# A change to a kernel

A Trainium2 kernel in raw Bass. Each change is traced through the code before it is run; then its result is given, and at the end why.

## The inputs

From the reference program:

~~~python
D_MODEL = 1024
BATCH = 1
SEQ = 256
DEPTH = 1
HEAD_DIM = 64
ROPE_THETA = 10000.0
EPS = 1e-6
NEG_INF = -1e30
DIL_GROUPS = ((128, 1), (512, 4), (2048, 16))
N_DIL_GROUPS = 3
DIL_HEADS_PER_GROUP = 4
DIL_HEADS = N_DIL_GROUPS * DIL_HEADS_PER_GROUP
DIL_WIDTH = DIL_HEADS * HEAD_DIM
DIL_OUT = DIL_HEADS_PER_GROUP * HEAD_DIM
DIFF_HEADS = D_MODEL // (2 * HEAD_DIM)
DIFF_QK_WIDTH = DIFF_HEADS * 2 * HEAD_DIM
DIFF_V_WIDTH = DIFF_HEADS * 2 * HEAD_DIM
DIFF_Q_BLOCK = 128
N_BRANCHES = 2
GATE_WIDTH = N_BRANCHES * D_MODEL
IN_WIDTH = 3 * DIL_WIDTH + 2 * DIFF_QK_WIDTH + DIFF_V_WIDTH + GATE_WIDTH
IN_SPLITS = (DIL_WIDTH, 2 * DIL_WIDTH, 3 * DIL_WIDTH,
             3 * DIL_WIDTH + DIFF_QK_WIDTH,
             3 * DIL_WIDTH + 2 * DIFF_QK_WIDTH,
             3 * DIL_WIDTH + 2 * DIFF_QK_WIDTH + DIFF_V_WIDTH)
PEER_HEADS = 8
PEER_N_KEYS = 128
PEER_N_EXPERTS = PEER_N_KEYS * PEER_N_KEYS
PEER_TOPK = 16
PEER_QUERY_DIM = 256
PEER_CHUNK = 128
CHUNK = 64
def setup_inputs(seed=0):
    out = dict(first_inputs(seed))
    for name, value in second_inputs(seed + 1).items():
        if name != "x":
            out[name + "_2"] = value
    return out
def setup_inputs(seed=0):
    import zlib
    import numpy as np
    out = dict(_drawn_inputs(seed))
    spreads = {}
    factors = {'norm1_g': 4.375,
     'b_gate': 6.56,
     'qn_a': 7.009,
     'kn_a': 8.0,
     'qn_b': 7.135,
     'kn_b': 8.0,
     'lam_q1': 2.89,
     'lam_q2': 8.0,
     'lam_k2': 4.349,
     'subln_g': 4.967,
     'norm2_g': 2.798,
     'hgrn_norm_2': 3.943,
     'xattn_norm_2': 7.337,
     'mem_norm_2': 3.67,
     'b_group_2': 23.988,
     'b_expert_2': 45.721,
     'final_norm_2': 8.021,
     'ffn_norm_2': 7.932}
    for name, (base, spread) in spreads.items():
        noise = np.random.default_rng([zlib.crc32(name.encode()), seed]).standard_normal(out[name].shape)
        drawn = base * np.exp(spread * noise) if base else spread * noise
        out[name] = __import__('jax').numpy.asarray(drawn.astype(out[name].dtype))
    for name, factor in factors.items():
        out[name] = (out[name] * factor).astype(out[name].dtype)
    return out
~~~

## The kernel

This version passes the check below. Parts that the changes do not touch are left out, as marked.

~~~python
import concourse.bass as bass
from concourse import mybir
from contextlib import ExitStack
import math
P = 128
S = 256
TT = S // P
D = 1024
DC = D // P
HD = 64
A_SLOTS, A_GROUPS = 4, 3
A_HEADS = A_SLOTS * A_GROUPS
# ... lines 13 to 15 left out
B_HEADS = 8
QK_W = 2 * A_W + 2 * D
GL_W = 2 * D
V_W = A_W + D
IN_W = QK_W + GL_W + V_W
# ... lines 21 to 30 left out
RH = 4
SEG = 64
LEVELS = 7
XH, XD = 4, 256
N_EXP, N_GRP, PER_GRP = 16, 4, 4
FE = 512
UW = 2048
NP = N_KEYS // 2
NB = NP // 2
NE = 8
GT = 8
GC = 32
ADA_GROUPS = 6 * D // UW
U_IN = ADA_GROUPS * DC
IN_BLOCKS = IN_W // 512
ADA_LATE = (ADA_GROUPS - 1) * DC
def in_at(k):
    return DC + k
U_PA = U_IN + 2 * IN_BLOCKS + 1
U_PB = U_PA + 1
U_WO = U_PB + 4
U_WQ = U_WO + 4
U_PEER = U_WQ + 8
# ... lines 54 to 59 left out
U_MOE = U_XO + 4
NU = U_MOE + 6 * N_EXP
EARLY, KEPT = 16, 6
WHOLE_0, WHOLE_1 = U_WQ + 2, U_PEER + EARLY
# ... lines 64 to 91 left out
def hybrid_block_then_mixer_memory_moe_kernel(nc, io):
    f32, f32r = mybir.dt.float32, mybir.dt.float32r
    i32, u32 = mybir.dt.int32, mybir.dt.uint32
    ALU, ACT, AX = mybir.AluOpType, mybir.ActivationFunctionType, mybir.AxisListType
    ctx = ExitStack()
    with ctx:
        def sb(name, shape, dt=f32):
            return ctx.enter_context(nc.sbuf_tensor(name, shape, dt))
        def sem(name):
            return ctx.enter_context(nc.semaphore(name))
        raw = sb("raw", [P, 2, UW])
        whi = sb("whi", [P, 2, UW], f32r)
        wlo = sb("wlo", [P, 2, UW], f32r)
        X = sb("X", [P, TT, D])
        H = sb("H", [P, TT, D])
        thi = sb("thi", [P, DC, S], f32r)
        tlo = sb("tlo", [P, DC, S], f32r)
        MOD = sb("MOD", [P, 6 * D])
# ... lines 110 to 117 left out
        with nc.sbuf_tensor("BIG", [P, 16384], f32) as big_tensor:
            BIG = big_tensor
        whi_b = sb("whi_b", [P, 2, UW], f32r)
        wlo_b = sb("wlo_b", [P, 2, UW], f32r)
        ps = ctx.enter_context(nc.psum_tensor("ps", [P, 8, 512], f32))
# ... lines 123 to 128 left out
        cT, siluc = col(DC), col(DC)
        sumsq, meansq, std, rstd = col(TT), col(TT), col(TT), col(TT)
        pos_i, pos = col(TT).bitcast(i32), col(TT)
        lam2, lam = col(2), col(1)
        a_max, a_nmax, a_sum, a_rec = col(2), col(2), col(2), col(2)
# ... lines 134 to 137 left out
        lb2, lb, omlb = col(2 * RH), col(RH), col(RH)
        warm = col(1)
        x_max, x_sum, x_rec = col(2), col(2), col(2)
        r_stat = col(8 * TT)
        big = BIG[:, :]
# ... lines 143 to 149 stand in the diff
        qk_gain = big[:, 15104:15360].rearrange("p (k d) -> p k d", k=4)
        subln = big[:, 15360:15488]
        inv_freq = big[:, 15488:15520]
        oa = big[:, 15520:15520 + TT * 256].rearrange("p (t n) -> p t n", t=TT)
        b_gate = mid[:, 4096:4096 + GL_W]
        gain = mid[:, 6144:7168]
# ... lines 156 to 161 stand in the diff
        sin = mid[:, 6272:6336].rearrange("p (t d) -> p t d", t=TT)
# ... lines 163 to 166 left out
        a_s = [big[:, i * 768:(i + 1) * 768] for i in range(2)]
        a_pT = [big[:, 1536 + i * 768:1536 + (i + 1) * 768] for i in range(2)]
        b_p = [big[:, IN_W + i * 512:IN_W + (i + 1) * 512] for i in range(2)]
        b_p2 = [big[:, IN_W + 1024 + i * 512:IN_W + 1536 + i * 512] for i in range(2)]
        b_pT = [big[:, IN_W + 2048 + i * 512:IN_W + 2560 + i * 512] for i in range(2)]
# ... lines 172 to 236 left out
        r_log = mid[:, 256:296].rearrange("p (t n) -> p t n", t=TT)
        r_prob = mid[:, 320:360].rearrange("p (t n) -> p t n", t=TT)
# ... lines 239 to 258 left out
        before = lup
# ... lines 260 to 268 left out
        raw_loaded = [sem("raw_loaded0"), sem("raw_loaded1")]
        unit_hi, unit_split, unit_used = sem("unit_hi"), sem("unit_split"), sem("unit_used")
# ... lines 271 to 275 left out
        dve_chain, act_chain = sem("dve_chain"), sem("act_chain")
# ... lines 277 to 288 stand in the diff
        qkT_done, qkT_even, qkT_odd = sem("qkT_done"), sem("qkT_even"), sem("qkT_odd")
        a_scored, a_masked, a_prob, a_tr, a_trT, a_pv, a_out = (
            sem("a_scored"), sem("a_masked"), sem("a_prob"), sem("a_tr"), sem("a_trT"), sem("a_pv"), sem("a_out"))
        b_scored, b_bias, b_prob, b_mix, b_tr, b_trT, b_pv, b_out = (
            sem("b_scored"), sem("b_bias"), sem("b_prob"), sem("b_mix"), sem("b_tr"), sem("b_trT"),
            sem("b_pv"), sem("b_out"))
# ... lines 295 to 297 left out
        oa_ready, ob_ready, g_full, g_free = sem("oa_ready"), sem("ob_ready"), sem("g_full"), sem("g_free")
# ... lines 299 to 306 stand in the diff
            sem("ro_copied"), sem("ro_sq"), sem("ro_ms"), sem("ro_std"))
        x_scored, x_bias, x_prob, x_norm, x_tr, x_trT, xo_full, xo_hi, xo_lo = (
# ... lines 309 to 315 stand in the diff
        m_loaded = [sem(f"m_loaded{i}") for i in range(RAW_RING)]
# ... lines 317 to 340 left out
        def ada_bank(g):
            return 0 if g == 2 else 4
# ... lines 343 to 350 left out
        def _(sp):
            stream = io["stream"]
            for k in range(2):
                sp.dma_start(raw[:, k, :], stream[k, :, :]).then_inc(raw_loaded[k], 16)
            def stream_units(first, last, whole):
                with sp.Fori(first // 2, last // 2) as i:
                    for k in range(2):
# ... lines 358 to 364 stand in the diff
                if u - 2 < WHOLE_1:
                    sp.wait_ge(unit_used, u - 2 - SPLIT_U + 1)
                else:
                    sp.wait_ge(unit_split, splits(u - 2) + 1)
                sp.dma_start(raw[:, u % 2, :], stream[apart.get(u, u), :, :]).then_inc(raw_loaded[u % 2], 16)
            stream_units(resume, U_MOE, WHOLE)
            def load(m, unit):
                if m >= RAW_RING:
                    sp.wait_ge(m_lo, halves_before(m - RAW_RING, 1) + 1)
                elif m >= 4:
                    sp.wait_ge(unit_split, splits(U_MOE) + m - 5)
                sp.dma_start(m_raw[m % RAW_RING], unit).then_inc(m_loaded[m % RAW_RING], 16)
            sp.wait_ge(rows_ready, ROWS[T_YB])
            for s in range(STEPS):
                if s == STEPS - PER_GRP:
                    sp.wait_ge(over_ready, 1)
                    over = sp.value_load(over_at[0:1, 0:1], min_val=0, max_val=6 * PER_GRP * (N_GRP - 1))
                def expert(e, k):
                    if e < N_EXP:
                        return stream[U_MOE + 6 * e + k, :, :]
                    at = over + (U_MOE + 6 * (e - N_EXP) + k)
# ... lines 386 to 393 left out
            for t in range(TT):
                sp.wait_ge(out_ready, t + 1)
                sp.dma_start(io["out"][t * P:(t + 1) * P, :], H[:, t, :]).then_inc(out_stored, 16)
# ... lines 397 to 463 left out
        def _(act):
# ... lines 465 to 470 left out
            def hi(u, off=0, at=None, at_off=None):
                s = u - SPLIT_U
                at, at_off = (u, off) if at is None else (at, at_off)
# ... lines 474 to 502 left out
            act.dma_start(ada_acc[0][0:1, :], io["b_ada"][0:UW].rearrange("(a n) -> a n", a=1)).then_inc(b_ada_loaded, 16)
# ... lines 504 to 509 left out
            nc.scalar.activation(siluc, cT, ACT.Silu).then_inc(siluc_ready, 1)
# ... lines 511 to 523 left out
            def in_out(b):
                w = 512 if b < IN_BLOCKS else 256
                for t in range(TT):
                    evac(2 * b + t, min(U_IN + 2 * b + 1, U_PA - 1), proj[:, t, 512 * b:512 * b + w], width=w)
# ... lines 528 to 531 left out
            in_block(4)
# ... lines 533 to 540 stand in the diff
            def squares(t):
# ... lines 542 to 564 left out
            for g in range(0, NQK // 4 * TT, 2):
                act.wait_ge(qkT_done, g + 1)
                t, b4 = g % TT, g // TT
                nc.scalar.activation(qkT[:, 4 * b4:4 * b4 + 4, t * P:(t + 1) * P],
                                     ps[:, 4 + g % 4, :].rearrange("p (b t) -> p b t", b=4), ACT.Copy).then_inc(qkT_even, 1)
# ... lines 570 to 574 left out
            for i in range(A_SLOTS * TT):
# ... lines 576 to 578 left out
                nc.scalar.activation(a_pT[i % 2], ps[:, 4:6, :].rearrange("p a n -> p (a n)")[:, 0:768], ACT.Copy
# ... lines 580 to 586 stand in the diff
                    act.wait_ge(b_tr, h - 1)
                for t in range(TT):
                    for m in range(2):
                        k = 4 * (h % 2) + 2 * m + t
                        nc.scalar.activation((b_p, b_p2)[m][h % 2][:, t * S:(t + 1) * S],
                                             ps[:, 2 * (h % 2) + m, t * S:(t + 1) * S], ACT.Exp,
                                             bias=b_max[:, k:k + 1], scale=HD ** -0.5,
# ... lines 594 to 601 left out
            act.wait_ge(b_out, B_HEADS)
            nc.scalar.activation(ob_sq, H[:, :, :].rearrange("p t n -> p (t n)"), ACT.Square).then_inc(ob_sqd, 1)
# ... lines 604 to 629 left out
            def early_act(i):
# ... lines 631 to 633 left out
                bank = 4 + i % 2 if i < NE else i % 2
# ... lines 635 to 646 left out
            for n in range(S // GT):
                c, k = n // (GC // GT), n % (GC // GT)
                act.wait_ge(g_full, n + 1)
                got = (ps[:, 4 + 2 * (n % 2):6 + 2 * (n % 2), :].rearrange("p a n -> p (a n)")
# ... lines 651 to 690 left out
                    hi(at_v(EARLY + k + 1), 4 * r)
# ... lines 692 to 699 stand in the diff
                evac(N_MT + u, U_MIX + u, mixT[:, 2 * u:2 * u + 2, :].rearrange("p b t -> p (b t)"))
            act.wait_ge(acc_free, N_MT + MIX_T)
            nc.scalar.activation(sig, hz, ACT.Sigmoid).then_inc(z_sig, 1)
            nc.scalar.activation(rk, hz, ACT.Sigmoid, scale=-1.0).then_inc(z_sig, 1)
            hi(U_MIX + MIX_T + 2)
            act.wait_ge(f_ready, 1)
            nc.scalar.activation(dec, sig, ACT.Ln).then_inc(f_log, 1)
# ... lines 707 to 714 left out
            nc.scalar.activation(conv_phi, conv_y, ACT.Copy).then_inc(conv_hi, 1)
# ... lines 716 to 723 left out
            for l in range(1, LEVELS + 2):
                act.wait_ge(lev_d, l)
                mark(nc.scalar.activation(lev_e[l % 2], lev_e[l % 2], ACT.Abs))
                settle()
                nc.scalar.activation(lev_e[l % 2], lev_e[l % 2], ACT.Exp, scale=-1.0).then_inc(lev_exp, 1)
# ... lines 729 to 758 left out
            for i in range(XH * TT):
# ... lines 760 to 763 left out
                nc.scalar.activation(x_pT[h % 2][:, :, t * P:(t + 1) * P],
                                     ps[:, 4 + i % 2, 0:S].rearrange("p (k t) -> p k t", k=TT),
                                     ACT.Copy).then_inc(x_trT, 1)
# ... lines 767 to 771 left out
            def m_high(m):
# ... lines 773 to 778 left out
                nc.scalar.activation(m_whi[m % W_RING], m_raw[m % RAW_RING], ACT.Copy).then_inc(m_hi, 2)
# ... lines 780 to 792 left out
            norm(5, X, acc_free, (N_XO + 3, N_XO + 4))
            for k in (0, 2):
                act.wait_ge(hf_tr, k + 1)
                nc.scalar.activation(hT[:, 4 * (k % 2):4 * (k % 2) + 4, k // 2 * P:(k // 2 + 1) * P],
# ... lines 797 to 804 stand in the diff
                    nc.scalar.activation(thi[:, 4 * q:4 * q + 4, b % 2 * P:(b % 2 + 1) * P],
                                         ps[:, 5 + q, :].rearrange("p (c t) -> p c t", c=4), ACT.Copy).then_inc(rows_hi, 1)
            def hidden_high(s):
                act.wait_ge(hid_tr, s + 1)
                nc.scalar.activation(phi[:, s % 2, :], ps[:, 2, :], ACT.Copy).then_inc(hid_hi, 1)
            def rows_out(b):
                act.wait_ge(m_used, 2 * (m_down(PER_GRP * (b + 1) - 1) + 2))
                for h in range(2):
                    nc.scalar.activation(y_rows[:, h * 512:(h + 1) * 512], ps[:, 3 + h, :], ACT.Copy).then_inc(y_copied, 1)
# ... lines 814 to 837 left out
        def _(dve):
# ... lines 839 to 879 left out
            def modulate(t, out_sem, scale, shift):
# ... lines 881 to 883 left out
                nc.vector.tensor_tensor(H[:, t, :], H[:, t, :], shift, ALU.add).then_inc(out_sem, 1)
            def root_mean(stat, width, ready, ms, rooted, count):
                dve.wait_ge(*ready)
                nc.vector.tensor_scalar(stat, stat, 1.0 / width, EPS, ALU.mult, ALU.add).then_inc(ms, 1)
                dve.wait_ge(rooted, count)
                mark(nc.vector.reciprocal(stat, stat))
                settle()
            nc.vector.memset(ada_acc[0], 0.0).then_inc(ada_zeroed, 1)
            nc.vector.memset(ones, 1.0).then_inc(ones_ready, 1)
            dve.wait_ge(siluc_ready, 1)
            dve.wait_ge(b_ada_loaded, 16)
# ... lines 895 to 924 stand in the diff
            norm(0, X, rows_ready, sc1, sh1, first_rows)
# ... lines 926 to 958 left out
            nc.vector.tensor_scalar(atmp, atmp, -1.0, math.pi / 2, ALU.mult, ALU.add).then_inc(angles_ready, 1)
# ... lines 960 to 966 stand in the diff
                mark(nc.vector.tensor_scalar(band, iota[:, :], pidx, float(t * P), ALU.subtract, ALU.subtract))
# ... lines 968 to 977 left out
            dve.wait_ge(sincos_ready, 2)
            hf32 = HD // 2
            for t in range(TT):
                for k in range(4):
                    g_lo, g_hi = qk_gain[:, k, 0:hf32], qk_gain[:, k, hf32:HD]
                    mark(nc.vector.tensor_tensor(rope_c[:, t, k, 0:hf32], cos[:, t, :], g_lo, ALU.mult))
                    mark(nc.vector.tensor_tensor(rope_c[:, t, k, hf32:HD], cos[:, t, :], g_hi, ALU.mult))
# ... lines 985 to 991 stand in the diff
            mark(nc.vector.tensor_scalar(subln, subln, 1.0 - LAM_INIT, None, ALU.mult))
            settle()
            kinds = ((0, 12), (12, 24), (24, 40), (40, 56))
            for t in range(TT):
                stat = qk_stat[:, t * QK_HEADS:(t + 1) * QK_HEADS]
                rows = proj[:, t, 0:QK_W].rearrange("p (h d) -> p h d", d=HD)
                rots = rot.rearrange("p (h d) -> p h d", d=HD)
                dve.wait_ge(qk_sq, t + 1)
                nc.vector.tensor_reduce(stat, rots, axis=AX.X, op=ALU.add).then_inc(qk_summed, 1)
# ... lines 1001 to 1013 left out
                for k, (a, b) in enumerate(kinds):
                    table = rope_c[:, t, k, :].unsqueeze(1).broadcast_to([P, b - a, HD])
                    mark(nc.vector.tensor_tensor(rows[:, a:b, :], rows[:, a:b, :], table, ALU.mult))
# ... lines 1017 to 1019 left out
                nc.vector.tensor_tensor(rows, rows, rots, ALU.add).then_inc(rope_done, 1)
                if t == 0:
# ... lines 1022 to 1027 stand in the diff
                t, b4 = g % TT, g // TT
                nc.vector.tensor_copy(qkT[:, 4 * b4:4 * b4 + 4, t * P:(t + 1) * P],
# ... lines 1030 to 1041 left out
            def a_inverse(i):
                b = i % 2
                dve.wait_ge(a_tr, i + 1)
                if i >= 2:
                    dve.wait_ge(a_out, i - 1)
                mark(nc.vector.reciprocal(a_rec[:, b:b + 1], a_sum[:, b:b + 1]))
            def a_rows(i):
# ... lines 1049 to 1055 stand in the diff
            a_mask(1)
            for i in range(n_a):
                a_inverse(i)
                ada_sum(DC + i)
                if i + 2 < n_a:
# ... lines 1061 to 1064 left out
            def b_maxima(h):
                b = h % 2
                dve.wait_ge(b_scored, h + 1)
                mark(nc.vector.tensor_reduce(b_max[:, 4 * b:4 * b + 4],
                                             ps[:, 2 * b:2 * b + 2, :].rearrange("p m (t n) -> p (m t) n", t=TT),
                                             axis=AX.X, op=ALU.max))
# ... lines 1071 to 1087 left out
                                                   r[:, t:t + 1], b_p2[b][:, t * S:(t + 1) * S],
                                                   ALU.mult, ALU.add).then_inc(b_mix, 1)
# ... lines 1090 to 1100 stand in the diff
                if h:
                    b_rows(h - 1)
                if h + 2 < B_HEADS:
                    b_maxima(h + 2)
# ... lines 1105 to 1111 stand in the diff
            root_mean(ob_stat, P, (dve_chain, chain[0]), ob_ms, ob_std, 1)
            obv = H[:, :, :].rearrange("p t (h d) -> p (t h) d", d=P)
            mark(nc.vector.tensor_tensor(obv, obv, ob_stat.unsqueeze(2).broadcast_to([P, TT * B_HEADS, P]), ALU.mult))
            settle()
            for t in range(TT):
                rows = obv[:, t * B_HEADS:(t + 1) * B_HEADS, :]
                nc.vector.tensor_tensor(rows, rows, subln.unsqueeze(1).broadcast_to([P, B_HEADS, P]),
                                        ALU.mult).then_inc(rows_ready, 1)
            def group(n, u, t, h, mul, out, first, last_sem, total=None):
                used(u)
                cols = slice(h * 512, (h + 1) * 512)
# ... lines 1123 to 1129 left out
                ins = nc.vector.tensor_tensor((out if total is None else total)[:, t, cols], out[:, t, cols], lin_tmp[n % 2],
                                              ALU.add)
                if last_sem is None:
# ... lines 1133 to 1139 stand in the diff
                t, h = n // 2, n % 2
                group(N_PA + n, U_PA, t, h, proj[:, t, GL0 + h * 512:GL0 + (h + 1) * 512], mixed, True, None)
# ... lines 1142 to 1147 stand in the diff
                lo(U_PB + 2 * b + 3)
            tr_low(T_MIXED)
            for b in range(2):
                lo(U_WO + 2 * b + 2)
                for t in range(TT):
                    group(N_WO + 2 * b + t, U_WO + 2 * b + 1, t, b, g1[:, b * 512:(b + 1) * 512], X, False,
# ... lines 1154 to 1179 left out
            for t in range(TT):
                v4 = top_v[t].rearrange("p (h s) k -> p h s k", s=2)
                settle()
                at = 0
# ... lines 1184 to 1257 left out
            def gated(i, off=0, place=None, buffers=None):
# ... lines 1259 to 1264 left out
                nc.vector.tensor_tensor(plo[:, i % 2, :], out, phi[:, i % 2, :].bitcast(f32),
                                        ALU.subtract).then_inc(w_lo, 1)
# ... lines 1267 to 1281 left out
            for first, count, place in ((EARLY + 2, NB - EARLY - 2, EARLY + 2), (NB, NP - NB, 0)):
                if first == NB:
                    dve.wait_ge(g_loaded, 32 * NB)
                with dve.Fori(0, count // 2) as r:
                    for k in range(2):
                        i = first + k
                        lo(at_u(i + 1), 4 * r)
# ... lines 1289 to 1294 stand in the diff
                if n % 2:
                    t = n // 2
                    settle()
                    nc.vector.tensor_tensor(X[:, t, :], X[:, t, :], mid[:, t * D:(t + 1) * D], ALU.add
# ... lines 1299 to 1311 left out
            for l in range(LEVELS):
                mark(nc.vector.tensor_scalar(lsh, lint, l, None, ALU.logical_shift_right))
                settle()
# ... lines 1315 to 1322 stand in the diff
            settle()
            mark(nc.vector.tensor_scalar(omlb, lb, -1.0, 1.0, ALU.mult, ALU.add))
# ... lines 1325 to 1327 left out
            dve.wait_ge(z_sig, 2)
# ... lines 1329 to 1335 left out
            last.then_inc(f_ready, 1)
# ... lines 1337 to 1398 left out
            def collect(l):
                dve.wait_ge(lev_full, l + 1)
                bank = 4 + 2 * (l % 2)
# ... lines 1402 to 1433 left out
            mark(nc.vector.tensor_reduce(rst, lev_q.rearrange("p b t -> p (b t)").rearrange("p (h d) -> p h d", d=P),
                                         axis=AX.X, op=ALU.add))
# ... lines 1436 to 1443 left out
            def residual(n0, u0, ahead):
                for b in range(2):
                    if 2 * b < ahead:
                        lo(u0 + 2 * b + 2)
                    for t in range(TT):
                        n = n0 + 2 * b + t
                        used(u0 + 2 * b + 1)
                        cols = slice(b * 512, (b + 1) * 512)
# ... lines 1452 to 1485 left out
            def m_low(m):
                dve.wait_ge(m_hi, 2 * (m + 1))
                nc.vector.tensor_tensor(m_wlo[m % W_RING], m_raw[m % RAW_RING], m_whi[m % W_RING].bitcast(f32),
                                        ALU.subtract).then_inc(m_lo, 2)
            def gate_low(m, x):
                half = slice(x * D, (x + 1) * D)
                for k in (m, m + 1):
                    dve.wait_ge(m_hi, halves_before(k, x) + 1)
                    nc.vector.tensor_tensor(m_wlo[k % W_RING][:, half], m_raw[k % RAW_RING][:, half],
                                            m_whi[k % W_RING][:, half].bitcast(f32), ALU.subtract).then_inc(m_lo, 1)
# ... lines 1496 to 1509 left out
            dve.wait_ge(r_full, 1)
            for t in range(TT):
                mark(nc.vector.tensor_tensor(r_log[:, t, :], ps[:, t, 0:20], r_bias, ALU.add))
            settle()
            NG5 = N_GRP + 1
            lv = r_log.rearrange("p t (g a) -> p (t g) a", a=4)
            pv5 = r_prob.rearrange("p t (g a) -> p (t g) a", a=4)
# ... lines 1517 to 1524 stand in the diff
            settle()
            mark(nc.vector.tensor_tensor(pv5, pv5, r_sum.unsqueeze(2).broadcast_to([P, TT * NG5, 4]), ALU.mult))
# ... lines 1527 to 1529 left out
            own = pv5.unsqueeze(3).broadcast_to([P, TT * NG5, 4, 4])
# ... lines 1531 to 1548 left out
            count = ps[:, 7, TT * N_GRP:(TT + 1) * N_GRP]
# ... lines 1550 to 1583 left out
            def gathered_low(b):
                for q in range(2):
                    dve.wait_ge(rows_hi, 2 * b + q + 1)
                    at = slice(b % 2 * P, (b % 2 + 1) * P)
# ... lines 1588 to 1603 left out
            def add_rows(b, t):
                for h in range(2):
                    cols = slice(h * 512, (h + 1) * 512)
# ... lines 1607 to 1651 left out
        def _(pe):
# ... lines 1653 to 1681 left out
            def block_rows(n, u, off=0, uoff=0, at=None, units=(0, 1), source=rows_of):
# ... lines 1683 to 1685 left out
                for k in units:
                    arrived((u if at is None else at) + k, uoff)
                    s = (u + k) % 2
                    for t in range(TT):
                        for c in range(4):
                            rows = slice(t * P, (t + 1) * P)
                            cols = slice(c * 512, (c + 1) * 512)
# ... lines 1693 to 1696 left out
            def block_T(out, u, uoff=0):
                arrived(u, uoff)
                s = u % 2
                for fb in range(2):
                    for c in range(DC):
                        cols = slice(c * 256 + fb * P, c * 256 + (fb + 1) * P)
# ... lines 1703 to 1711 left out
            def whole_T(out, u, quarters=range(4)):
                if 0 in quarters:
                    pe.wait_ge(raw_loaded[u % 2], 16 * (u // 2 + 1))
                for q in quarters:
                    fb = q // 2
                    for c in range(q % 2 * 4, q % 2 * 4 + 4):
                        cols = slice(c * 256 + fb * P, c * 256 + (fb + 1) * P)
                        last = nc.tensor.matmul(out[:, fb * S:(fb + 1) * S], raw[:, u % 2, cols], h2T[:, c, :],
# ... lines 1720 to 1733 stand in the diff
            for b in range(2):
                block_rows(2 * b, U_IN + 2 * b, at=in_at(2 * b))
# ... lines 1736 to 1738 left out
            u = U_PA - 1
            arrived(in_at(u - U_IN))
            for t in range(TT):
                n = N_PA - 2 + t
                free_bank(n)
                for c in range(DC):
                    rows = slice(t * P, (t + 1) * P)
                    cols = slice(c * 256, (c + 1) * 256)
# ... lines 1747 to 1763 left out
            def a_scores(i):
# ... lines 1765 to 1768 left out
                for k, g in enumerate(a_groups(t)):
                    hd = g * A_SLOTS + h
                    part = slice(HD * (hd % 2), HD * (hd % 2) + HD)
# ... lines 1772 to 1774 left out
            def a_transposes(i):
                b = i % 2
                pe.wait_ge(a_prob, i + 1)
                if i:
                    pe.wait_ge(a_trT, i)
                trp = ps[:, 4:6, :].rearrange("p a n -> p (a n)")
                for k in range(6):
                    last = nc.tensor.transpose(trp[:, k * P:(k + 1) * P], a_s[b][:, k * P:(k + 1) * P], ident[:, :])
                last.then_inc(a_tr, 1)
            def a_values(i):
                t, h, b = i // A_SLOTS, i % A_SLOTS, i % 2
                if i >= 2:
                    pe.wait_ge(a_out, i - 1)
# ... lines 1788 to 1827 stand in the diff
                if h >= 2:
                    pe.wait_ge(b_out, h - 1)
                elif h == 0:
                    pe.wait_ge(a_out, n_a)
# ... lines 1832 to 1857 stand in the diff
            arrived(U_PA)
            for n in range(4):
                t, h = n // 2, n % 2
                free_bank(N_PA + n)
                for c in range(2):
                    cols = slice(c * D + h * 512, c * D + (h + 1) * 512)
                    rows = slice(t * P, (t + 1) * P)
# ... lines 1865 to 1870 stand in the diff
                block_rows(N_PB + 2 * b, U_PB + 2 * b)
            transposes(T_MIXED, H)
# ... lines 1873 to 1875 left out
            transposes(T_H2, H)
# ... lines 1877 to 1930 left out
            def values_of(i, u, off=0, uoff=0):
                arrived(u, uoff)
                pe.wait_ge(w_lo, i + 1 + off)
                for j in range(2):
                    for t in range(TT):
                        for h in range(2):
                            rows = slice(j * S + t * P, j * S + (t + 1) * P)
                            cols = slice(j * D + h * 512, j * D + (h + 1) * 512)
# ... lines 1939 to 2182 left out
def kernel(**inputs):
# ... lines 2184 to 2208 left out
    for name, a in arrays.items():
        feeds[f"in_{name}_dram"] = np.ascontiguousarray(a)
        io[name] = nc.dram_tensor(f"in_{name}_dram", a.shape, _mybir.dt.from_np(a.dtype), kind="ExternalInput").ap()
    io["out"] = nc.dram_tensor("out_dram", (S, D), _mybir.dt.float32, kind="ExternalOutput").ap()
# ... lines 2213 to 2215 left out
~~~

## The check

Each version is built for the chip and then run in the instruction-level simulator with its race detector on. The run must end, and the outputs must be finite and agree with the reference within bounds. A version can fail by a data race, a semaphore race, a deadlock, NaN or inf, wrong values, a read of memory that it has not written, or a refusal by the build. The simulator fills memory that was never written with NaN and refuses most reads of bytes that still belong to an earlier tile.

## Change 1, to the kernel above

~~~diff
--- before.py
+++ after.py
@@ -143,7 +143,7 @@
         mid = MID[:, :]
         mod = MOD[:, :].rearrange("p (m d) -> p m d", m=6)
         sh1, sc1, g1, sh2, sc2, g2 = (mod[:, m, :] for m in range(6))
-        ada_acc = [big[:, 0:UW], H[:, :, :].rearrange("p t n -> p (t n)"), big[:, 0:UW]]
+        ada_acc = [big[:, 0:UW], H[:, 0, :], big[:, 0:D]]
         ones = big[:, 16128:16128 + P]
         proj = big[:, 0:TT * IN_W].rearrange("p (t n) -> p t n", t=TT)
         lam_vec = big[:, 14848:15104].rearrange("p (k d) -> p k d", k=4)
@@ -156,6 +156,7 @@
         masks = MOD[:, 0:1024]
         rope_c = MOD[:, 1024:1536].rearrange("p (t k d) -> p t k d", t=TT, k=4)
         rope_s = MOD[:, 1536:2048].rearrange("p (t k d) -> p t k d", t=TT, k=4)
+        silu_wide = MOD[:, 1024:2048].rearrange("p (c n) -> p c n", c=DC)
         rot = mid[:, 0:QK_W]
         ang = mid[:, 6144:6208].rearrange("p (t d) -> p t d", t=TT)
         cos = mid[:, 6208:6272].rearrange("p (t d) -> p t d", t=TT)
@@ -277,12 +278,13 @@
         siluc_ready, ones_ready = sem("siluc_ready"), sem("ones_ready")
         ada_zeroed, b_ada_loaded, b_ada_late = sem("ada_zeroed"), sem("b_ada_loaded"), sem("b_ada_late")
         b_gate_loaded = sem("b_gate_loaded")
-        ada_full, ada_free = sem("ada_full"), sem("ada_free")
+        ada_full, ada_free, ada_used = sem("ada_full"), sem("ada_free"), sem("ada_used")
+        silu_spread = sem("silu_spread")
         x_ready, norm_ss, norm_ms, norm_std = sem("x_ready"), sem("norm_ss"), sem("norm_ms"), sem("norm_std")
         rows_ready, tr_done, tr_hi, tr_lo = sem("rows_ready"), sem("tr_done"), sem("tr_hi"), sem("tr_lo")
         acc_free, keys_scored = sem("acc_free"), sem("keys_scored")
-        angles_ready, sincos_ready, lam_dots, lam_exp = (
-            sem("angles_ready"), sem("sincos_ready"), sem("lam_dots"), sem("lam_exp"))
+        angles_ready, sincos_ready, small_logs, small_exps = (
+            sem("angles_ready"), sem("sincos_ready"), sem("small_logs"), sem("small_exps"))
         qk_sq, qk_summed, qk_ms, qk_std, rope_done = (
             sem("qk_sq"), sem("qk_summed"), sem("qk_ms"), sem("qk_std"), sem("rope_done"))
         gate_biased, gate_ready = sem("gate_biased"), sem("gate_ready")
@@ -299,8 +301,8 @@
         g_spilled, g_loaded = [sem("g_spilled0"), sem("g_spilled1")], sem("g_loaded")
         h2_joined, s_spilled, s_loaded = sem("h2_joined"), [sem("s_spilled0"), sem("s_spilled1")], [sem(f"s_loaded{k}") for k in range(4)]
         gelu_done, w_done, w_hi, w_lo = sem("gelu_done"), sem("w_done"), sem("w_hi"), sem("w_lo")
-        lb_diff, lb_exp, z_sig, f_ready, f_log, lev_d, lev_exp, lev_qk, lev_full, lev_free = (
-            sem("lb_diff"), sem("lb_exp"), sem("z_sig"), sem("f_ready"), sem("f_log"), sem("lev_d"), sem("lev_exp"), sem("lev_qk"),
+        z_sig, f_ready, f_log, lev_d, lev_exp, lev_qk, lev_full, lev_free = (
+            sem("z_sig"), sem("f_ready"), sem("f_log"), sem("lev_d"), sem("lev_exp"), sem("lev_qk"),
             sem("lev_full"), sem("lev_free"))
         conv_ready, conv_hi, conv_lo, ro_full, ro_copied, ro_sq, ro_ms, ro_std = (
             sem("conv_ready"), sem("conv_hi"), sem("conv_lo"), sem("ro_full"),
@@ -309,7 +311,7 @@
             sem("x_scored"), sem("x_bias"), sem("x_prob"), sem("x_norm"), sem("x_tr"), sem("x_trT"),
             sem("xo_full"), sem("xo_hi"), sem("xo_lo"))
         hf_tr, hf_even, hf_odd = sem("hf_tr"), sem("hf_even"), sem("hf_odd")
-        r_full, r_ready, r_exp = sem("r_full"), sem("r_ready"), sem("r_exp")
+        r_full = sem("r_full")
         grp_ready, grp_counted, over_ready = sem("grp_ready"), sem("grp_counted"), sem("over_ready")
         diag_ready, dest_full, slots_ready, toks_ready = (
             sem("diag_ready"), sem("dest_full"), sem("slots_ready"), sem("toks_ready"))
@@ -358,7 +360,14 @@
                         sp.wait_ge(unit_split, 2 * i + (k - 1 - whole))
                         sp.dma_start(raw[:, k, :], stream[bass.ds(2 * i + k, 1), :, :].rearrange("a p n -> (a p) n")
                                      ).then_inc(raw_loaded[k], 16)
-            stream_units(2, WHOLE_0 + 2, 0)
+            late = U_PA - ADA_LATE
+            stream_units(2, late + 1, 0)
+            for u in range(late + 1, U_PA + 3):
+                sp.wait_ge(unit_split, u - 1)
+                if u - 2 >= late and u - 2 < U_PA:
+                    sp.wait_ge(ada_used, u - 1 - late)
+                sp.dma_start(raw[:, u % 2, :], stream[u, :, :]).then_inc(raw_loaded[u % 2], 16)
+            stream_units(U_PA + 3, WHOLE_0 + 2, 0)
             apart = {at_u(i): u_from(i) for i in range(NP)} | {at_v(i): v_from(i) for i in range(NP)}
             resume = U_PEER + 2 * EARLY + 2
             for u in range(WHOLE_0 + 2, resume):
@@ -533,8 +542,8 @@
             act.wait_ge(angles_ready, 1)
             nc.scalar.activation(sin, ang, ACT.Sin).then_inc(sincos_ready, 1)
             nc.scalar.activation(cos, atmp, ACT.Sin).then_inc(sincos_ready, 1)
-            act.wait_ge(lam_dots, 1)
-            nc.scalar.activation(lam2, lam2, ACT.Exp).then_inc(lam_exp, 1)
+            act.wait_ge(small_logs, 1)
+            nc.scalar.activation(lam2, lam2, ACT.Exp).then_inc(small_exps, 1)
             in_block(5)
             in_block(6)
             act.wait_ge(acc_free, 2 * (QK_W // 512))
@@ -580,7 +589,7 @@
                                      ).then_inc(a_trT, 1)
             def b_copy(h):
                 act.wait_ge(b_tr, h + 1)
-                nc.scalar.activation(b_pT[h % 2], ps[:, 4 + h % 2, :], ACT.Copy).then_inc(b_trT, 1)
+                nc.scalar.activation(b_pT[h % 2], ps[:, 4, :], ACT.Copy).then_inc(b_trT, 1)
             def b_exp(h):
                 act.wait_ge(b_bias, h + 1)
                 if h >= 2:
@@ -692,8 +701,8 @@
             hi(U_MIX + 1)
             norm(2, X, x_ready, (3, 4))
             tr_high(T_MIX)
-            act.wait_ge(lb_diff, 1)
-            nc.scalar.activation(lb, lb, ACT.Exp).then_inc(lb_exp, 1)
+            act.wait_ge(small_logs, 2)
+            nc.scalar.activation(lb, lb, ACT.Exp).then_inc(small_exps, 1)
             norm(3, mem, mem_loaded, (16, 16))
             for u in range(MIX_T):
                 hi(U_MIX + u + 2)
@@ -797,8 +806,8 @@
                                      ps[:, 4 + k, :].rearrange("p (c t) -> p c t", c=4), ACT.Copy).then_inc(hf_even, 1)
             m_high(2)
             m_high(3)
-            act.wait_ge(r_ready, 1)
-            nc.scalar.activation(r_prob, r_log, ACT.Exp).then_inc(r_exp, 1)
+            act.wait_ge(small_logs, 3)
+            nc.scalar.activation(r_prob, r_log, ACT.Exp).then_inc(small_exps, 1)
             def gathered_high(b):
                 for q in range(2):
                     act.wait_ge(rows_moved, 2 * b + q + 1)
@@ -895,30 +904,31 @@
             def ada_sum(u):
                 g, c = u // DC, u % DC
                 at = u if g == 0 else U_PA - ADA_LATE + u - DC
+                cols = slice(0 if g == 0 else D, UW)
                 dve.wait_ge(raw_loaded[at % 2], 16 * (at // 2 + 1))
                 if c:
                     dve.wait_ge(unit_split, at)
                 if g and c == 0:
-                    last = nc.vector.tensor_scalar(ada_acc[g], raw[:, at % 2, :], siluc[:, 0:1], None, ALU.mult)
+                    last = nc.vector.tensor_scalar(ada_acc[g], raw[:, at % 2, cols], siluc[:, 0:1], None, ALU.mult)
                 else:
-                    last = nc.vector.scalar_tensor_tensor(ada_acc[g], raw[:, at % 2, :], siluc[:, c:c + 1], ada_acc[g],
+                    last = nc.vector.scalar_tensor_tensor(ada_acc[g], raw[:, at % 2, cols], siluc[:, c:c + 1], ada_acc[g],
                                                           ALU.mult, ALU.add)
                 last.then_inc(unit_split, 1)
-            def ada_rows(g):
-                dve.wait_ge(ada_full, g + 1)
+            def ada_rows():
+                dve.wait_ge(ada_full, 1)
                 for m in range(4):
-                    row = 4 * g + m
-                    plus = 1.0 if row // 2 in (1, 4) else 0.0
-                    got, out = ps[:, ada_bank(g) + m, :], MOD[:, row * 512:(row + 1) * 512]
-                    if g == 0:
-                        last = nc.vector.tensor_scalar(out, got, plus, None, ALU.add)
-                    else:
-                        last = nc.vector.scalar_tensor_tensor(out, got, plus, out, ALU.add, ALU.add)
-                    last.then_inc(ada_free, 1)
+                    nc.vector.tensor_scalar(MOD[:, m * 512:(m + 1) * 512], ps[:, 4 + m, :], 1.0 if m // 2 else 0.0, None,
+                                            ALU.add).then_inc(ada_free, 1)
+            def ada_out(m, ready, count):
+                dve.wait_ge(ready, count)
+                for k in range(2):
+                    out = mod[:, m, k * 512:(k + 1) * 512]
+                    nc.vector.scalar_tensor_tensor(out, ps[:, 6 + k, :], 1.0 if m == 4 else 0.0, out, ALU.add, ALU.add
+                                                   ).then_inc(ada_free, 1)
             def first_rows():
                 for u in range(3, DC):
                     ada_sum(u)
-                ada_rows(0)
+                ada_rows()
                 dve.wait_ge(ada_free, 4)
             for u in range(3):
                 ada_sum(u)
@@ -960,7 +970,7 @@
             lam_prod = mid[:, 6912:7040].rearrange("p (a d) -> p a d", a=2)
             mark(nc.vector.tensor_tensor(lam_prod, lam_vec[:, 0:4:2, :], lam_vec[:, 1:4:2, :], ALU.mult))
             settle()
-            nc.vector.tensor_reduce(lam2, lam_prod, axis=AX.X, op=ALU.add).then_inc(lam_dots, 1)
+            nc.vector.tensor_reduce(lam2, lam_prod, axis=AX.X, op=ALU.add).then_inc(small_logs, 1)
             in_block(5)
             for t, at in ((0, 0), (1, 768)):
                 band = masks[:, at:at + S]
@@ -985,7 +995,7 @@
                     mark(nc.vector.scalar_tensor_tensor(rope_s[:, t, k, 0:hf32], sin[:, t, :], -1.0, g_hi,
                                                         ALU.mult, ALU.mult))
                     mark(nc.vector.tensor_tensor(rope_s[:, t, k, hf32:HD], sin[:, t, :], g_lo, ALU.mult))
-            dve.wait_ge(lam_exp, 1)
+            dve.wait_ge(small_exps, 1)
             mark(nc.vector.tensor_scalar(lam, lam2[:, 0:1], lam2[:, 1:2], LAM_INIT, ALU.subtract, ALU.add))
             settle()
             mark(nc.vector.tensor_scalar(lam, lam, -1.0, None, ALU.mult))
@@ -1022,6 +1032,7 @@
                     lo(U_IN + 20)
             in_block(13)
             in_block(14)
+            nc.vector.tensor_copy(silu_wide, siluc.unsqueeze(2).broadcast_to([P, DC, P])).then_inc(silu_spread, 1)
             dve.wait_ge(gate_biased, TT)
             for g in range(1, NQK // 4 * TT, 2):
                 dve.wait_ge(qkT_done, g + 1)
@@ -1049,7 +1060,7 @@
                 t, h, b = i // A_SLOTS, i % A_SLOTS, i % 2
                 dve.wait_ge(a_pv, i + 1)
                 settle()
-                nc.vector.tensor_scalar(oa[:, t, h * HD:(h + 1) * HD], ps[:, 6 + b, 0:HD], a_rec[:, b:b + 1], None,
+                nc.vector.tensor_scalar(oa[:, t, h * HD:(h + 1) * HD], ps[:, 5, 256 + b * HD:256 + (b + 1) * HD], a_rec[:, b:b + 1], None,
                                         ALU.mult).then_inc(a_out, 1)
             n_a = A_SLOTS * TT
             a_mask(0)
@@ -1090,11 +1101,12 @@
             def b_rows(h):
                 dve.wait_ge(b_pv, h + 1)
                 nc.vector.tensor_copy(H[:, :, h * P:(h + 1) * P],
-                                      ps[:, 6 + h % 2, 0:TT * P].rearrange("p (t n) -> p t n", t=TT)).then_inc(b_out, 1)
+                                      ps[:, 5, h % 2 * 256:h % 2 * 256 + 256].rearrange("p (t n) -> p t n", t=TT)).then_inc(b_out, 1)
             b_maxima(0)
             b_maxima(1)
             dve.wait_ge(b_ada_late, 16)
-            ada_rows(1)
+            ada_out(2, ada_used, DC)
+            ada_out(3, ada_full, 2)
             for h in range(B_HEADS):
                 b_weights(h)
                 ada_sum(2 * DC + h)
@@ -1105,7 +1117,7 @@
             b_rows(B_HEADS - 1)
             lo(U_PA)
             lo(U_PA + 1)
-            ada_rows(2)
+            ada_out(4, ada_used, 2 * DC)
             tr_low(T_OA)
             dve.wait_ge(ob_sqd, 1)
             mark(nc.vector.tensor_reduce(ob_stat, ob_sq.rearrange("p (h d) -> p h d", d=P), axis=AX.X, op=ALU.add))
@@ -1133,7 +1145,7 @@
                     mark(ins)
                 else:
                     ins.then_inc(last_sem, 1)
-            dve.wait_ge(ada_free, 4 * ADA_GROUPS)
+            dve.wait_ge(ada_free, 10)
             lo(U_PA + 2)
             dve.wait_ge(gate_ready, TT)
             for n in range(4):
@@ -1142,6 +1154,8 @@
             tr_low(T_OB)
             for b in range(2):
                 lo(U_PB + 2 * b + 2)
+                if b == 0:
+                    ada_out(5, ada_full, 3)
                 for t in range(TT):
                     group(N_PB + 2 * b + t, U_PB + 2 * b + 1, t, b, proj[:, t, GL0 + D + b * 512:GL0 + D + (b + 1) * 512],
                           mixed, False, rows_ready if b == 1 else None, H)
@@ -1289,6 +1303,7 @@
                         gated(i, 2 * r, place + k)
                         lo(at_v(i), 4 * r)
             used(U_MIX - 1)
+            dve.wait_ge(ada_free, 12)
             for n in range(4):
                 cols = slice(n % 2 * 512, (n % 2 + 1) * 512)
                 mark(nc.vector.tensor_tensor(mid[:, n * 512:(n + 1) * 512], ps[:, n, :], g2[:, cols], ALU.mult))
@@ -1315,8 +1330,8 @@
                 mark(nc.vector.scalar_tensor_tensor(lmask[:, l, :], lsh, 1.0, lup, ALU.is_equal, ALU.mult))
                 settle()
             dve.wait_ge(mix_loaded, 48)
-            nc.vector.tensor_tensor(lb, lb2[:, RH:2 * RH], lb2[:, 0:RH], ALU.subtract).then_inc(lb_diff, 1)
-            dve.wait_ge(lb_exp, 1)
+            nc.vector.tensor_tensor(lb, lb2[:, RH:2 * RH], lb2[:, 0:RH], ALU.subtract).then_inc(small_logs, 1)
+            dve.wait_ge(small_exps, 2)
             mark(nc.vector.tensor_scalar(lb, lb, 1.0, None, ALU.add))
             settle()
             mark(nc.vector.reciprocal(lb, lb))
@@ -1517,8 +1532,8 @@
             mark(nc.vector.tensor_reduce(r_sum, lv, axis=AX.X, op=ALU.max))
             settle()
             nc.vector.tensor_tensor(lv, lv, r_sum.unsqueeze(2).broadcast_to([P, TT * NG5, 4]),
-                                    ALU.subtract).then_inc(r_ready, 1)
-            dve.wait_ge(r_exp, 1)
+                                    ALU.subtract).then_inc(small_logs, 1)
+            dve.wait_ge(small_exps, 3)
             mark(nc.vector.tensor_reduce(r_sum, pv5, axis=AX.X, op=ALU.add))
             settle()
             mark(nc.vector.reciprocal(r_sum, r_sum))
@@ -1720,14 +1735,28 @@
                                                 start=c == 0, stop=c == DC - 1)
                 if 3 in quarters:
                     last.then_inc(unit_used, 1)
-            def ada_sums(g, units):
+            def ada_sums(units):
                 pe.wait_ge(unit_split, units)
                 for m in range(4):
-                    last = nc.tensor.matmul(ps[:, ada_bank(g) + m, :], ones, ada_acc[g][:, m * 512:(m + 1) * 512],
+                    last = nc.tensor.matmul(ps[:, 4 + m, :], ones, ada_acc[0][:, m * 512:(m + 1) * 512],
+                                            start=True, stop=True)
+                last.then_inc(ada_full, 1)
+            def ada_half(g, c):
+                at = U_PA - ADA_LATE + (g - 1) * DC + c
+                pe.wait_ge(raw_loaded[at % 2], 16 * (at // 2 + 1))
+                for m in range(2):
+                    last = nc.tensor.matmul(ps[:, 6 + m, :], silu_wide[:, c, :], raw[:, at % 2, m * 512:(m + 1) * 512],
+                                            start=c == 0, stop=c == DC - 1)
+                last.then_inc(ada_used, 1)
+            def ada_summed_half(g, free):
+                pe.wait_ge(unit_split, U_PA - ADA_LATE + g * DC)
+                pe.wait_ge(ada_free, free)
+                for m in range(2):
+                    last = nc.tensor.matmul(ps[:, 6 + m, :], ones, ada_acc[g][:, m * 512:(m + 1) * 512],
                                             start=True, stop=True)
                 last.then_inc(ada_full, 1)
             pe.wait_ge(ones_ready, 1)
-            ada_sums(0, DC)
+            ada_sums(DC)
             pe.wait_ge(consts_ready, 3)
             transposes(T_H1, H)
             split_rows(T_H1)
@@ -1788,40 +1817,44 @@
                 pe.wait_ge(a_trT, i + 1)
                 for k in range(6):
                     hd = a_groups(t)[k // 2] * A_SLOTS + h
-                    last = nc.tensor.matmul(ps[:, 6 + b, 0:HD], a_pT[b][:, k * P:(k + 1) * P],
+                    last = nc.tensor.matmul(ps[:, 5, 256 + b * HD:256 + (b + 1) * HD], a_pT[b][:, k * P:(k + 1) * P],
                                             proj[:, k % 2, V0 + hd * HD:V0 + (hd + 1) * HD], start=k == 0, stop=k == 5)
                 last.then_inc(a_pv, 1)
             n_a = A_SLOTS * TT
             a_scores(0)
             a_scores(1)
+            pe.wait_ge(silu_spread, 1)
+            ada_half(1, 0)
             for i in range(n_a):
                 a_transposes(i)
                 if i + 2 < n_a:
                     a_scores(i + 2)
                 if i:
                     a_values(i - 1)
+                if i + 1 < DC:
+                    ada_half(1, i + 1)
             a_values(n_a - 1)
             def b_scores(h):
                 if h >= 2:
                     pe.wait_ge(b_prob, 4 * (h - 1))
                 elif h == 0:
                     pe.wait_ge(a_masked, n_a)
-                for m in range(2):
-                    part = slice(HD * m, HD * m + HD)
-                    for t in range(TT):
+                for t in range(TT):
+                    for m in range(2):
+                        part = slice(HD * m, HD * m + HD)
                         last = nc.tensor.matmul(ps[:, 2 * (h % 2) + m, t * S:(t + 1) * S],
                                                 qkT[part, 12 + h, t * P:(t + 1) * P],
                                                 qkT[part, 20 + h, :], start=True, stop=True)
                 last.then_inc(b_scored, 1)
             def b_transposes(h):
                 pe.wait_ge(b_mix, TT * (h + 1))
-                if h >= 2:
-                    pe.wait_ge(b_trT, h - 1)
-                elif h == 0:
+                if h:
+                    pe.wait_ge(b_trT, h)
+                else:
                     pe.wait_ge(a_trT, n_a)
                 for t in range(TT):
                     for k in range(2):
-                        last = nc.tensor.transpose(ps[:, 4 + h % 2, (2 * t + k) * P:(2 * t + k + 1) * P],
+                        last = nc.tensor.transpose(ps[:, 4, (2 * t + k) * P:(2 * t + k + 1) * P],
                                                    b_p[h % 2][:, t * S + k * P:t * S + (k + 1) * P], ident[:, :])
                 last.then_inc(b_tr, 1)
             def b_values(h):
@@ -1832,26 +1865,23 @@
                 pe.wait_ge(b_trT, h + 1)
                 for t in range(TT):
                     for k in range(2):
-                        last = nc.tensor.matmul(ps[:, 6 + h % 2, t * P:(t + 1) * P],
+                        last = nc.tensor.matmul(ps[:, 5, h % 2 * 256 + t * P:h % 2 * 256 + (t + 1) * P],
                                                 b_pT[h % 2][:, (2 * t + k) * P:(2 * t + k + 1) * P],
                                                 proj[:, k, V0 + A_W + h * P:V0 + A_W + (h + 1) * P],
                                                 start=k == 0, stop=k == 1)
                 last.then_inc(b_pv, 1)
             b_scores(0)
             b_scores(1)
-            pe.wait_ge(a_trT, n_a)
-            pe.wait_ge(a_out, n_a)
-            ada_sums(1, U_PA - DC)
-            pe.wait_ge(ada_free, 4 * 2)
+            ada_summed_half(1, 6)
+            pe.wait_ge(ada_free, 8)
             for h in range(B_HEADS):
                 b_transposes(h)
                 if h:
                     b_values(h - 1)
                 if h + 2 < B_HEADS:
                     b_scores(h + 2)
+                ada_half(2, h)
             b_values(B_HEADS - 1)
-            ada_sums(2, U_PA)
-            pe.wait_ge(ada_free, 4 * ADA_GROUPS)
             pe.wait_ge(b_trT, B_HEADS)
             transposes(T_OA, oa)
             split_rows(T_OA)
@@ -1865,6 +1895,7 @@
                     last = mm3(ps[:, (N_PA + n) % 4, :], thi[:, c, rows], tlo[:, c, rows], whi[:, U_PA % 2, cols],
                                wlo[:, U_PA % 2, cols], c == 0, c == 1)
             last.then_inc(unit_used, 1)
+            ada_summed_half(2, 10)
             transposes(T_OB, H)
             split_rows(T_OB)
             for b in range(2):
~~~

### Trace

1. Hunks in order.
- `ada_acc[1]` becomes `H[:, 0, :]` and `ada_acc[2]` becomes `big[:, 0:D]`, both 1024 wide.
- `silu_wide` takes MOD columns 1024:2048, over `rope_c` and `rope_s`.
- Semaphores: `ada_used` and `silu_spread` are new. `small_logs` and `small_exps` replace the lam, lb and r pairs.
- SP: a Python loop loads units late+1..U_PA+2, with extra waits on `ada_used`.
- `b_copy` reads bank 4 only.
- DVE: `ada_sum` takes columns D:UW for late groups. `ada_rows` serves group 0, and `ada_out` serves mod rows 2..5 from banks 6 and 7. `a_rows` and `b_rows` read bank 5.
- PE: `ada_half` accumulates in banks 6 and 7, and `ada_summed_half` writes the same banks. `a_values` moves to bank 5 columns 256:384, and `b_values` to both halves of bank 5. `b_transposes` uses bank 4, and the `b_scores` loops swap.

2. Unit numbers. A_W is not printed, but 12 heads of 64 give 768, so IN_W = 3584 + 2048 + 1792 = 7424 and IN_BLOCKS = 14. Then U_IN = 24, U_PA = 53, late = 37. `stream_units(2, 38, 0)` loads 2..37. The loop covers 38..55, and `stream_units(56, 66, 0)` covers 56..65. No gap or repeat results.

3. Can raw be overwritten under PE? Unit 39 replaces 37 and waits for `ada_used` at 39-1-37 = 1. Unit 46 waits for 8, and unit 54 (replacing 52) for 16. The DVE half is held by `unit_split` at u-1. Both readers are covered.

4. Can these waits deadlock? In phase A at trip i, PE issues `ada_half(1, i+1)`, needing unit 38+i. That load needs unit_split 37+i, supplied by `ada_sum(DC+i-1)`, which follows `a_inverse(i-1)` and a_tr = i. For i=0 it needs 37, covered by units 0..36. For i=6 unit 44 needs split 43 and ada_used 6, both earlier work. In phase B, h=0 needs unit 45: split 44 and ada_used 7. For h=7, unit 52 needs split 51, after `ada_sum` of h=6. No cycle appears in the printed lines.

5. Is `silu_wide` written before use, and after rope? DVE copies siluc after both rope trips and increments `silu_spread`. PE waits for 1 before `ada_half(1, 0)`. Rope reads on DVE precede it and are marked, and the `settle()` before the last rope add covers them. Masks occupy 0:1024, so they do not overlap. The product sums siluc[k] times raw[k, n] over partitions, which equals the ones-matmul of the scaled sum.

6. `ada_free` counting: 4 after `ada_rows`, 6 after `ada_out(2)`, then 8, 10, 12. PE waits 6 before reusing banks 6 and 7, 8 before group 2, and 10 before the last half. DVE reaches `ada_out(2)` after `b_maxima(1)`, whose scores PE has already issued. `ada_full` goes 1, 2, 3, matching its waits. Bias and the plus of 1.0 for row 4 are kept, and each `ada_out` has one PSUM input.

7. Shared small semaphores: only DVE raises `small_logs` and only ACT raises `small_exps`, in order 1, 2, 3, with one wait between steps. Nothing mixes.

8. Do banks 6 and 7 have another user in phase A? The qkT copies use 4 + g % 4; g=10 and 11 are the last in 6 and 7. The waits guarding this before `a_scores` are left out, so no finding rests on it. The banks of `transposes` are also left out, so T_OA and T_OB against banks 5 to 7 cannot be judged.

9. Accumulation bits: `a_values` clears bits of bank 5 with start at k=0, but transposes are finished groups and keep their data. The two t groups in `b_values` follow each other. Partial sums in 6 and 7 are alone in their banks. The values would be right if accesses did not meet.

10. Now bank 5 in phase A, with time. `a_transposes(i)` writes `trp[:, k * P:(k + 1) * P]` for six blocks: bank 4 and bank 5 columns 0:256. Then a_tr = i+1 releases the ACT copy of `ps[:, 4:6, :]` columns 0:768, which reads bank 5. PE goes on to `a_values(i-1)`, which writes `ps[:, 5, 256 + b * HD:...]`. Does PE wait for that copy? Its wait is `pe.wait_ge(a_trT, i + 1)` with its own index i-1, so a_trT >= i. The running copy raises a_trT to i+1.
At i=1: transposes(1) give a_tr = 2; ACT begins copy 1; `a_values(0)` needs only a_trT 1, held already, because `a_transposes(1)` waited for it. At i=4: a_values(3) needs a_trT 4 and a_out 2, while copy 4 raises a_trT to 5. At i=7 the same holds with 7 and 8.
So PE writes and ACT reads bank 5 in all quadrants with no order. Bytes differ (0:256 against 256:384), but the Trainium skill on PSUM says two engines on one bank and quadrant collide even at disjoint columns, and that guarding must go by bank.

11. Might `a_scores(i+2)` order it? It stands between them, but its printed role concerns score banks. Part of it is left out; a wait on a_trT i+1 there would be needed, and at i=6 and 7 `a_scores` is not issued at all. Those trips stay open whatever it holds.

12. A second pair: `a_rows(i)` on DVE reads bank 5 after a_pv. PE then runs `a_transposes(i+2)`, waiting for a_prob and a_trT, never a_out, and writes bank 5 columns 0:256. Before the change the values sat in banks 6 and 7, apart from the transposes.

13. Phase B: `b_rows(h-1)` reads one half of bank 5 after b_pv = h. `b_values(h)` writes the other half and waits for `b_out` only at h-1, which means rows up to h-2. At h=3, b_out 2 suffices while `b_rows(2)` may be reading. This is another unordered pair in one bank. `b_transposes` in bank 4 waits for b_trT = h, so that bank is clean.

14. The `b_scores` swap: row tiles at partitions 0 and 64 alternate between two banks. Each bank receives one row tile only, so the rule on row tiles holds.

15. Weighing: streaming, counts, bias and semaphore sharing close. Bank 5 does not: in phase A the matmuls of `a_values` are free to run during the ACT copy on nearly every trip, and DVE reads meet PE writes too. The doubt is that bytes are disjoint, so a byte-level detector could let the version pass with correct values. The forecast is a data race of the PSUM bank kind, first between the copy for a_trT and `a_values`.

Verdict before the run: it fails with a data race (chance of passing: 42 in 100).

### Result

The version failed with a data race.

~~~text
PsumBankConflict: PSUM bank conflict (core 0): Activation READ(ps) and the earlier PE WRITE(ps) both use PSUM bank 5, partitions 0-31, and nothing orders them: the earlier instruction is PE instruction #830 and engine Activation is only synchronized with PE instructions through #821.
Prior Instruction I-5542 :  PE Matmult out=[dt.float32@ps_set+2816:[[4096, 128], [1, 64]]] in=[dt.float32@BIG_set+13568:[[16384, 128], [1, 64]], dt.float32@BIG_set+2176:[[16384, 128], [1, 128]]] start_tensor_calc=False stop_tensor_calc=True tile_size=(128, 128) tile_position=(0, 0)  update:S[a_pv]++1
Current Instruction I-1041 : ACT Activation wait:S[a_tr]>=2 out=[dt.float32@BIG_set+2304:[[16384, 128], [1, 768]]] in=[dt.float32@ps_set+2048:[[4096, 128], [1, 768]], 0, 1, 0] func=ActivationFunctionType.Copy  update:S[a_trT]++1
~~~

## Trying a fix

Step 10 found it: PE #830, the matmul raising `a_pv`, writes bank 5 at column 256, unordered with the ACT copy that waits for `a_tr` 2. Steps 12 and 13 name the DVE pairs. Waits must order bank 5, likely for T_OA after the last `b_rows` too.

~~~diff
--- before.py
+++ after.py
@@ -1807,4 +1807,6 @@
                 if i:
                     pe.wait_ge(a_trT, i)
+                if i >= 2:
+                    pe.wait_ge(a_out, i - 1)
                 trp = ps[:, 4:6, :].rearrange("p a n -> p (a n)")
                 for k in range(6):
@@ -1813,7 +1815,7 @@
             def a_values(i):
                 t, h, b = i // A_SLOTS, i % A_SLOTS, i % 2
-                if i >= 2:
-                    pe.wait_ge(a_out, i - 1)
-                pe.wait_ge(a_trT, i + 1)
+                if i:
+                    pe.wait_ge(a_out, i)
+                pe.wait_ge(a_trT, min(i + 2, n_a))
                 for k in range(6):
                     hd = a_groups(t)[k // 2] * A_SLOTS + h
@@ -1859,7 +1861,7 @@
                 last.then_inc(b_tr, 1)
             def b_values(h):
-                if h >= 2:
-                    pe.wait_ge(b_out, h - 1)
-                elif h == 0:
+                if h:
+                    pe.wait_ge(b_out, h)
+                else:
                     pe.wait_ge(a_out, n_a)
                 pe.wait_ge(b_trT, h + 1)
@@ -1884,4 +1886,5 @@
             b_values(B_HEADS - 1)
             pe.wait_ge(b_trT, B_HEADS)
+            pe.wait_ge(b_out, B_HEADS)
             transposes(T_OA, oa)
             split_rows(T_OA)
~~~

Bank 5 now passes from transposes to the ACT copy, to the value matmuls, to the DVE rows and back. Each added count is raised by work already issued when PE waits, so no cycle shows, though parts of the ACT and DVE loops are left out. The main risk is a second fault hidden so far: the banks of `transposes`, or the place of `mixed` against `ada_acc[2]`, which PE now reads late. A pass is somewhat more likely than not. Chance of passing: 72 in 100.

The patched version failed with a data race.

~~~text
RaceCondition: Single-core race (core 0)
WRITE(BIG) without proper synchronization with prior op READ(BIG) which is PE instruction #1075, but this WRITE is only synchronized with PE instructions through #1074.
Prior Instruction I-5891 :  PE Matmult wait:S[ada_free]>=10 out=[dt.float32@ps_set+3072:[[4096, 128], [1, 512]]] in=[dt.float32@BIG_set:[[16384, 128], [1, 512]], dt.float32@BIG_set+16128:[[16384, 128], [1, 128]]] start_tensor_calc=True stop_tensor_calc=True tile_size=(128, 128) tile_position=(0, 0) 
Current Instruction I-3039 : DVE TensorTensor wait:S[unit_used]>=30 out=[dt.float32@BIG_set:[[16384, 128], [1, 512]]] in=[dt.float32@ps_set+1024:[[4096, 128], [1, 512]], dt.float32@BIG_set+3584:[[16384, 128], [1, 512]]] op=AluOpType.mult  update:S[acc_free]++1
~~~

### A second try, on top of the first

The bank 5 fault is gone, and a second one that it hid now shows. PE #1075, waiting for `ada_free` 10, is the first matmul of `ada_summed_half(2, 10)`: it reads `ones` at 16128 and `ada_acc[2]` at BIG 0:512. The DVE product reads `proj` at 3584, GL0 for n=0, writes BIG 0:512, so `mixed` overlies that accumulator, and waits only for `unit_used` 30. PE raises that on the last `U_PA` matmul, just before #1075. The change caused this by moving the sum behind the block and dropping `ada_rows(2)`, which made DVE wait for it. DVE must wait for `ada_full` 3 before the four groups, since that increment sits on the last of the two reads. The sum keeps its place, so banks 6 and 7 and PE's order stay as planned.

~~~diff
--- before.py
+++ after.py
@@ -1149,4 +1149,5 @@
             lo(U_PA + 2)
             dve.wait_ge(gate_ready, TT)
+            dve.wait_ge(ada_full, 3)
             for n in range(4):
                 t, h = n // 2, n % 2
~~~

Both matmuls that read BIG 0:1024 now precede the first write of `mixed`. PE reaches them without any of these groups: it needs `U_PA` split, `ada_free` 10 and banks freed by earlier blocks, all supplied before the new wait, so no cycle shows. The later wait in `ada_out(5, ada_full, 3)` stays true. What remains is a third fault further on, such as banks 6 and 7 under `transposes`, whose lines are left out. Chance of passing: 81 in 100.

The patched version passed the check.

The run confirms that `dve.wait_ge(ada_full, 3)` ends the second race and that no third fault shows; the patched version was not run on a chip. The patch cures both faults. It gives up some overlap: `a_values(i - 1)` now waits for copy i, transposes wait for rows, and in phase A the two halves of bank 5 no longer alternate freely. The `b_out` wait before T_OA rests on the left-out banks of `transposes`; no run tested it, or any other hunk of the first patch, alone.

## Why change 1 failed

The rule is on the Trainium skill's PSUM page: two engines on one bank and quadrant collide even at disjoint columns, so waits must go by bank and quadrant, not by column. Before the change the values stood in `ps[:, 6 + b, 0:HD]`, and that separate bank protected them. By that page an overlap on a chip raises `PSUM_COLLISION` and mostly spoils the read, so a chip would be harmed too when the two overlap (not run).

The second fault is an ordinary write after read: storage that two tensors share may be rewritten by an engine other than the reader's only after a wait that covers its last reader. A count raised by the instruction before that reader does not cover it.

The trace in hindsight. Step 10 decided the first fault, with the exact pair at i=1: copy 1 against `a_values(0)`.

Step 4 has one false count: "unit 52 needs split 51, after `ada_sum` of h=6". Split 51 is raised by unit 50, which is h=5; h=6 is unit 51 and raises it to 52. The no-cycle result stands.

Step 11 rested on left-out lines of `a_scores`; the message settles it for copy 1: nothing orders the two and the PE write came first, so no wait on `a_trT` 2 stands before `a_values(0)`.

Step 12's pair is likely, since DVE lines are left out, and no run reported it. Step 13 is false at its example h=3. PE issues `b_values(3)` after `b_transposes(4)`, which waits for `b_mix` 10. DVE raises that count in `b_weights(4)`, after `b_rows(2)` in its loop, so the two are ordered. This takes `b_mix` to be raised by `b_weights`, whose body is partly left out. The same chain orders every h up to 6. The pair is open only at h=7: `b_values(7)` follows no further transposes and waits for `b_out` 6, while `b_rows(6)` comes after `b_weights(7)`. No run reported it. The patched version orders the pairs of both steps, with `a_out` before the transposes and `pe.wait_ge(b_out, h)` before `b_values`. Step 8 stays resting on unseen waits.

The trace missed the second fault. Step 1 lists `ada_acc[2]` at `big[:, 0:D]` and step 6 follows the late sum's counts, but no step asks who writes those bytes before PE reads them. The address of `mixed` is not printed, so the message was needed to show the overlap.

To carry over. When a change moves results into the spare columns of a PSUM bank, list every engine access to that whole bank, including the tail of a view that spans two banks. For each pair on two different engines that shares a quadrant, find a wait or a chain of waits that orders it, and follow that chain through the other semaphores and each engine's program order; disjoint columns order nothing. When it also moves a read later, find the next writer of those bytes and a wait that covers the moved read.
